# Splitting the down-projection weights into high and low parts with an accumulating DMA

A Trainium2 kernel in Tile, reviewed for correctness before it was run.

## The reference

~~~python
import math
import jax, jax.numpy as jnp
from jax import lax
import numpy as np
D_MODEL = 1024
BATCH = 1
SEQ = 512
DEPTH = 2
N_MEM = 256
HEAD_DIM = 64
N_MEM_HEADS = 4
MEM_WIDTH = N_MEM_HEADS * HEAD_DIM
CONV_WIDTH = D_MODEL - MEM_WIDTH
CONV_K = 3
N_Q_HEADS = CONV_WIDTH // HEAD_DIM
N_KV_HEADS = 4
GROUP = N_Q_HEADS // N_KV_HEADS
Q_WIDTH = N_Q_HEADS * HEAD_DIM
KV_WIDTH = N_KV_HEADS * HEAD_DIM
A_PROJ = 3 * CONV_WIDTH + MEM_WIDTH
B_PROJ = Q_WIDTH + MEM_WIDTH
WINDOW = 128
BLOCK = 128
REL_BUCKETS = 32
REL_MAX_DIST = 128
D_FF = ((8 * D_MODEL + 3 * 256 - 1) // (3 * 256)) * 256
N_A = DEPTH // 2
N_B = DEPTH - N_A
EPS = 1e-5
kernel_name = 'yoco_shortconv_swa_sink_hybrid'
def rmsnorm(x, g):
    x32 = x.astype(jnp.float32)
    y = x32 * lax.rsqrt(jnp.mean(x32 * x32, axis=-1, keepdims=True) + EPS)
    return (y * g.astype(jnp.float32)).astype(x.dtype)
def _rel_bucket(dist):
    max_exact = REL_BUCKETS // 2
    d = jnp.maximum(dist, 1).astype(jnp.float32)
    large = max_exact + (jnp.log(d / max_exact) / math.log(REL_MAX_DIST / max_exact)
                         * (REL_BUCKETS - max_exact)).astype(jnp.int32)
    large = jnp.minimum(large, REL_BUCKETS - 1)
    return jnp.where(dist < max_exact, dist, large)
def _band_geometry(n_blocks):
    qi = jnp.arange(BLOCK, dtype=jnp.int32)[:, None]
    kj = jnp.arange(2 * BLOCK, dtype=jnp.int32)[None, :]
    dist = qi + BLOCK - kj
    in_window = (dist >= 0) & (dist < WINDOW)
    first = (jnp.arange(n_blocks) == 0)[:, None, None]
    mask = in_window[None] & ~(first & (kj[None] < BLOCK))
    bucket = _rel_bucket(jnp.maximum(dist, 0))
    return mask, bucket
def _band(t):
    bsz, s = t.shape[0], t.shape[1]
    tb = t.reshape(bsz, s // BLOCK, BLOCK, N_KV_HEADS, HEAD_DIM)
    prev = jnp.concatenate([jnp.zeros_like(tb[:, :1]), tb[:, :-1]], axis=1)
    return jnp.concatenate([prev, tb], axis=2)
def _short_conv(u, b_gate, c_gate, w):
    v = c_gate * u
    s = v.shape[1]
    vp = jnp.pad(v, ((0, 0), (CONV_K - 1, 0), (0, 0)))
    conv = w[0] * vp[:, 0:s] + w[1] * vp[:, 1:s + 1] + w[2] * vp[:, 2:s + 2]
    return b_gate * conv
def _swa_sinks(q, k_band, v_band, sinks, rel_bias, mask, bucket):
    bsz, s, _ = q.shape
    nb = s // BLOCK
    qb = q.reshape(bsz, nb, BLOCK, N_KV_HEADS, GROUP, HEAD_DIM)
    logits = jnp.einsum('bnqhgd,bnjhd->bnhgqj', qb, k_band).astype(jnp.float32) * (HEAD_DIM ** -0.5)
    bias = jnp.transpose(rel_bias.astype(jnp.float32)[bucket], (2, 0, 1))
    bias = bias.reshape(N_KV_HEADS, GROUP, BLOCK, 2 * BLOCK)
    logits = jnp.where(mask[None, :, None, None], logits + bias, -jnp.inf)
    sink = sinks.astype(jnp.float32).reshape(N_KV_HEADS, GROUP, 1, 1)
    m = jnp.maximum(jnp.max(logits, axis=-1, keepdims=True), sink)
    p = jnp.exp(logits - m)
    denom = jnp.sum(p, axis=-1, keepdims=True) + jnp.exp(sink - m)
    probs = (p / denom).astype(v_band.dtype)
    out = jnp.einsum('bnhgqj,bnjhd->bnqhgd', probs, v_band)
    return out.reshape(bsz, s, Q_WIDTH)
def _mem_attention(q_mem, mem_k, mem_v):
    bsz, s = q_mem.shape[0], q_mem.shape[1]
    logits = jnp.einsum('bshd,bmhd->bhsm', q_mem, mem_k).astype(jnp.float32) * (HEAD_DIM ** -0.5)
    probs = jax.nn.softmax(logits, axis=-1).astype(mem_v.dtype)
    return jnp.einsum('bhsm,bmhd->bshd', probs, mem_v).reshape(bsz, s, MEM_WIDTH)
def setup_inputs(seed: int = 0) -> dict:
    key = jax.random.key(seed)
    ks = jax.random.split(key, 20)
    def nrm(k, shape, scale):
        return jax.random.normal(k, shape, jnp.float32) * scale
    def gain(k, shape):
        return 1.0 + nrm(k, shape, 0.05)
    return {
        'x': nrm(ks[0], (BATCH, SEQ, D_MODEL), 1.0),
        'mem': nrm(ks[1], (BATCH, N_MEM, D_MODEL), 1.0),
        'norm_mix': gain(ks[2], (DEPTH, D_MODEL)),
        'norm_ffn': gain(ks[3], (DEPTH, D_MODEL)),
        'a_w_in': nrm(ks[4], (N_A, D_MODEL, A_PROJ), D_MODEL ** -0.5),
        'a_conv_w': nrm(ks[5], (N_A, CONV_K, CONV_WIDTH), CONV_K ** -0.5),
        'a_w_out': nrm(ks[6], (N_A, CONV_WIDTH + MEM_WIDTH, D_MODEL), (CONV_WIDTH + MEM_WIDTH) ** -0.5),
        'kv_norm': gain(ks[7], (D_MODEL,)),
        'w_kv': nrm(ks[8], (D_MODEL, 2 * KV_WIDTH), D_MODEL ** -0.5),
        'b_w_q': nrm(ks[9], (N_B, D_MODEL, B_PROJ), D_MODEL ** -0.5),
        'b_sinks': nrm(ks[10], (N_B, N_Q_HEADS), 0.5),
        'b_w_out': nrm(ks[11], (N_B, Q_WIDTH + MEM_WIDTH, D_MODEL), (Q_WIDTH + MEM_WIDTH) ** -0.5),
        'rel_bias': nrm(ks[12], (REL_BUCKETS, N_Q_HEADS), 0.5),
        'mem_norm': gain(ks[13], (D_MODEL,)),
        'w_mem_kv': nrm(ks[14], (DEPTH, D_MODEL, 2 * MEM_WIDTH), D_MODEL ** -0.5),
        'w_gate': nrm(ks[15], (DEPTH, D_MODEL, D_FF), D_MODEL ** -0.5),
        'w_up': nrm(ks[16], (DEPTH, D_MODEL, D_FF), D_MODEL ** -0.5),
        'w_down': nrm(ks[17], (DEPTH, D_FF, D_MODEL), D_FF ** -0.5),
        'final_norm': gain(ks[18], (D_MODEL,)),
    }
def reference(x, mem, norm_mix, norm_ffn, a_w_in, a_conv_w, a_w_out, kv_norm, w_kv,
              b_w_q, b_sinks, b_w_out, rel_bias, mem_norm, w_mem_kv, w_gate, w_up, w_down,
              final_norm):
    bsz, s, _ = x.shape
    mask, bucket = _band_geometry(s // BLOCK)
    mem_n = rmsnorm(mem, mem_norm)
    k_band = None
    v_band = None
    for i in range(DEPTH):
        if i == N_A:
            kv = rmsnorm(x, kv_norm) @ w_kv
            k, v = jnp.split(kv, 2, axis=-1)
            k_band = _band(k.reshape(bsz, s, N_KV_HEADS, HEAD_DIM))
            v_band = _band(v.reshape(bsz, s, N_KV_HEADS, HEAD_DIM))
        mem_kv = mem_n @ w_mem_kv[i]
        mk, mv = jnp.split(mem_kv, 2, axis=-1)
        mk = mk.reshape(bsz, N_MEM, N_MEM_HEADS, HEAD_DIM)
        mv = mv.reshape(bsz, N_MEM, N_MEM_HEADS, HEAD_DIM)
        h = rmsnorm(x, norm_mix[i])
        if i < N_A:
            proj = h @ a_w_in[i]
            u, b_gate, c_gate, q_mem = jnp.split(
                proj, [CONV_WIDTH, 2 * CONV_WIDTH, 3 * CONV_WIDTH], axis=-1)
            y_tok = _short_conv(u, b_gate, c_gate, a_conv_w[i])
            w_out = a_w_out[i]
        else:
            j = i - N_A
            proj = h @ b_w_q[j]
            q, q_mem = jnp.split(proj, [Q_WIDTH], axis=-1)
            y_tok = _swa_sinks(q, k_band, v_band, b_sinks[j], rel_bias, mask, bucket)
            w_out = b_w_out[j]
        y_mem = _mem_attention(q_mem.reshape(bsz, s, N_MEM_HEADS, HEAD_DIM), mk, mv)
        x = x + jnp.concatenate([y_tok, y_mem], axis=-1) @ w_out
        h = rmsnorm(x, norm_ffn[i])
        x = x + (jax.nn.silu(h @ w_gate[i]) * (h @ w_up[i])) @ w_down[i]
    return rmsnorm(x, final_norm)
_drawn_inputs = setup_inputs
def setup_inputs(seed=0):
    import zlib
    import numpy as np
    out = dict(_drawn_inputs(seed))
    spreads = {}
    factors = {'kv_norm': 6.881, 'b_sinks': 8.0, 'mem_norm': 8.0}
    for name, (base, spread) in spreads.items():
        noise = np.random.default_rng([zlib.crc32(name.encode()), seed]).standard_normal(out[name].shape)
        drawn = base * np.exp(spread * noise) if base else spread * noise
        out[name] = __import__('jax').numpy.asarray(drawn.astype(out[name].dtype))
    for name, factor in factors.items():
        out[name] = (out[name] * factor).astype(out[name].dtype)
    return out
~~~

## The kernel before

This version passed the check below.

~~~python
import math
from contextlib import ExitStack
import concourse.bass as bass
import concourse.tile as tile
from concourse import mybir
from concourse.masks import make_identity
from concourse._compat import with_exitstack
F32 = mybir.dt.float32
FR = mybir.dt.float32r
AF = mybir.ActivationFunctionType
ALU = mybir.AluOpType
AX = mybir.AxisListType
P = 128
D = 1024
S = 512
KD = D // P
N_MEM = 256
HD = 64
N_MEM_HEADS = 4
N_Q_HEADS = 12
N_KV_HEADS = 4
GROUP = N_Q_HEADS // N_KV_HEADS
CONV_WIDTH = 768
NCH = CONV_WIDTH // P
CONV_K = 3
WINDOW = 128
REL_BUCKETS = 32
REL_MAX_DIST = 128
D_FF = 2816
KF = D_FF // P
EPS = 1e-5
SCALE = HD ** -0.5
BIG = -1.0e30
NB = S // P
ORDER_A = (0, 1, 2, 6, 3, 7, 4, 5)
ORDER_B = (6, 7, 0, 1, 2, 3, 4, 5)
HEAD_STEPS, QUERY_STEPS, SOFTMAX_STEPS, SPLIT_STEPS = 2, 3, 7, 3
AHEAD = 2
WARM = 7
G_MIX0, G_MIX1, G_FFN0, G_FFN1, G_KV, G_MEM, G_FIN = (8 * i for i in range(7))
C_CONV = 56
C_SINK = C_CONV + NCH * CONV_K
N_SMALL = C_SINK + N_Q_HEADS
@with_exitstack
def yoco_kernel(ctx: ExitStack, tc: tile.TileContext, io: dict):
    nc = tc.nc
    const = ctx.enter_context(tc.tile_pool(name="const", bufs=1))
    slots = ctx.enter_context(tc.tile_pool(name="slots", bufs=6))
    wraw = ctx.enter_context(tc.tile_pool(name="wraw", bufs=2))
    wspl = ctx.enter_context(tc.tile_pool(name="wspl", bufs=3))
    tmp = ctx.enter_context(tc.tile_pool(name="tmp", bufs=3))
    psum = ctx.enter_context(tc.tile_pool(name="psum", bufs=8, space=bass.MemoryType.PSUM))
    def slot(name, dt=F32, n=S):
        t = slots.tile([P, S], dt, tag="s", name=name)
        return t if n == S else t[:, :n]
    def wide(name, dt=FR):
        return slots.tile([P, 2, S], dt, tag="d", name=name, bufs=31)
    def probs(name):
        t = slots.tile([P, 2, S], F32, tag="p", name=name, bufs=3)
        return t.rearrange("p a (b j) -> p (a b) j", j=256)
    def pair_of(name):
        t = wide(name)
        return t[:, 0, :], t[:, 1, :]
    def ps(name):
        return psum.tile([P, 512], F32, tag="ps", name=name)
    def mm3(out, w, x, first, last):
        nc.tensor.matmul(out, lhsT=w[0], rhs=x[0], start=first, stop=False)
        nc.tensor.matmul(out, lhsT=w[0], rhs=x[1], start=False, stop=False)
        nc.tensor.matmul(out, lhsT=w[1], rhs=x[0], start=False, stop=last)
    def split(src, hi, lo):
        nc.scalar.copy(out=hi, in_=src)
        nc.vector.tensor_tensor(out=lo, in0=src, in1=hi.bitcast(F32), op=ALU.subtract)
    def scaled_split(src, g, hi, lo):
        nc.scalar.activation(hi, src, AF.Copy, scale=g)
        nc.vector.scalar_tensor_tensor(out=lo, in0=src, scalar=g, in1=hi.bitcast(F32),
                                       op0=ALU.mult, op1=ALU.subtract)
        return hi, lo
    small = const.tile([P, N_SMALL], F32, name="small")
    nc.scalar.dma_start(out=small, in_=io["small"])
    ident = const.tile([P, P], F32, name="ident")
    make_identity(nc, ident)
    ones = const.tile([P, P], F32, name="ones")
    nc.vector.memset(ones, 1.0)
    mhalf = const.tile([P, 4], F32, name="mhalf")
    nc.vector.memset(mhalf, -0.5)
    loaded = const.tile([P, 1], F32, name="loaded")
    nc.scalar.activation(loaded, ones[:, 0:1], AF.Square)
    warm = ps("warm")
    for i in range(WARM):
        nc.tensor.matmul(warm[:, :P], lhsT=ones, rhs=ones, start=True, stop=True)
    def gain(c, k):
        return small[:, c + k:c + k + 1]
    def weight_order():
        def mem_kv(i):
            yield from (io["w_mem_k"][i, m] for m in range(2))
            yield from (io["w_mem_v"][i, c] for c in range(2))
        def out(w0, w1):
            yield from (w0[k] for k in range(4))
            yield from (w1[m] for m in range(4))
        def ffn(i):
            for f in range(KF):
                yield io["w_gate"][i, f]
                yield io["w_up"][i, f]
            for m in range(KD):
                for c in range(0, KF, 8):
                    yield io["w_down"][i, m][:, c * P:min(c + 8, KF) * P]
        yield from (io["a_w0"][k] for k in range(KD))
        yield from (io["a_w_in"][2 + i] for i in range(3))
        yield from (io["a_w_in"][5 + i] for i in range(3))
        yield from mem_kv(0)
        yield from (io["a_w_in"][i] for i in (0, 1, 8, 9, 10))
        yield from mem_kv(1)
        yield from (io["a_w_in"][i] for i in (11, 12, 13))
        yield from out(io["a_w_out0"], io["a_w_out"])
        yield from ffn(0)
        yield from (io["b_w_q"][NCH + m] for m in range(2))
        yield from (io["w_k"][m] for m in range(2))
        yield from (io["w_v"][c] for c in range(2))
        yield from (io["b_w_q"][m] for m in range(NCH))
        yield from out(io["b_w_out0"], io["b_w_out"])
        yield from ffn(1)
    def weight_stream():
        def load(n, src):
            w = src.shape[-1]
            raw = wraw.tile([P, D], F32, tag="raw", name=f"raw{n}")[:, :w]
            hi = wspl.tile([P, D], FR, tag="whi", name=f"whi{n}")[:, :w]
            lo = wspl.tile([P, D], FR, tag="wlo", name=f"wlo{n}")[:, :w]
            if n == 0:
                for c in range(0, w, 256):
                    nc.sync.dma_start(out=raw[:, c:c + 256], in_=src[:, c:c + 256])
                    split(raw[:, c:c + 256], hi[:, c:c + 256], lo[:, c:c + 256])
                return hi, lo
            nc.sync.dma_start(out=raw, in_=src)
            split(raw, hi, lo)
            return hi, lo
        ready = []
        for n, src in enumerate(weight_order()):
            ready.append(load(n, src))
            if len(ready) > AHEAD:
                yield ready.pop(0)
        yield from ready
    weights = weight_stream()
    def cols(w, k, n=P):
        return tuple(t[:, k * n:(k + 1) * n] for t in w)
    class Background:
        def __init__(self):
            self.now, self.items, self.heads, self.n, self.next_head = 0, [], [], 0, 0
        def after(self, steps, fn):
            self.n += 1
            self.items.append((self.now + steps, self.n, fn))
            self.items.sort(key=lambda i: i[:2])
        def tick(self):
            self.now += 1
            while self.items and self.items[0][0] <= self.now:
                self.items.pop(0)[2]()
            if self.heads and self.now >= max(self.next_head, self.heads[0][0]):
                self.next_head = max(self.next_head + HEAD_STEPS, self.now + HEAD_STEPS - 0.5)
                self.heads.pop(0)[1]()
        def until(self, done):
            while not done():
                self.tick()
    bg = Background()
    x = [const.tile([P, S], F32, name=f"x{k}") for k in range(KD)]
    class Norm:
        def __init__(self, name, n=S, split_last=False):
            self.name, self.n, self.ready, self.split_last = name, n, 0, split_last
            self.acc = tmp.tile([P, n], F32, tag=f"sqacc{n}", name=f"sqa_{name}", bufs=1)
            self.row = tmp.tile([P, n], F32, tag=f"rb{n}", name=f"rb_{name}", bufs=1)
            self.col = const.tile([P, 4], F32, name=f"rcol_{name}")
            self.parts, self.row_psum = {}, {}
        def add(self, src, k, t0=0, t1=None):
            t1 = self.n if t1 is None else t1
            if k == 0:
                nc.scalar.activation(self.acc, src, AF.Square)
                return
            sq = slot(f"sq_{self.name}{k}_{t0}", F32, t1 - t0)
            nc.scalar.activation(sq, src, AF.Square)
            if k < KD - 1 or not self.split_last:
                nc.gpsimd.tensor_tensor(out=self.acc, in0=self.acc, in1=sq, op=ALU.add)
            if k == KD - 1:
                self.parts[t0] = (sq, t1)
        def column(self, t0=0):
            sq, t1 = self.parts[t0]
            nt, name = (t1 - t0) // P, f"{self.name}{t0}"
            pss = ps(f"ss_{name}")
            for t in range(nt):
                parts = (self.acc[:, t0:t1], sq) if self.split_last else (self.acc[:, t0:t1],)
                for i, a in enumerate(parts):
                    nc.tensor.matmul(pss[:, t:t + 1], lhsT=a[:, t * P:(t + 1) * P], rhs=ones[:, 0:1],
                                     start=i == 0, stop=i == len(parts) - 1)
            r = self.col[:, t0 // P:t1 // P]
            nc.vector.tensor_scalar(out=r, in0=pss[:, :nt], scalar1=1.0 / D, scalar2=EPS,
                                    op0=ALU.mult, op1=ALU.add)
            self.last = nc.gpsimd.tensor_tensor(out=r, in0=r, in1=mhalf[:, :nt], op=ALU.pow).ins
        def finish(self, t0=0, copied=True):
            t1 = self.parts[t0][1]
            pb = ps(f"rb_{self.name}{t0}")[:, :t1 - t0]
            for t in range(t0, t1, P):
                nc.tensor.transpose(out=pb[:, t - t0:t - t0 + P], in_=self.col[:, t // P:t // P + 1].broadcast_to([P, P]),
                                    identity=ident)
            self.row_psum[t0] = pb
            if copied:
                nc.scalar.copy(out=self.row[:, t0:t1], in_=pb)
            self.ready = t1
        def later(self, first, second, t0=0):
            bg.after(first, lambda: self.column(t0))
            bg.after(second, lambda: self.finish(t0))
    def project(xg, name, nk=KD):
        acc = ps(f"p_{name}")
        for k in range(nk):
            if k % 8 == 0:
                w = next(weights)
            mm3(acc, cols(w, k % 8), xg[k], k == 0, k == nk - 1)
            if k % 2 == 1:
                bg.tick()
        return acc
    def times_r(acc, norm, name, scale=None):
        bg.until(lambda: norm.ready == S)
        t = slot(name)
        if scale is None:
            nc.vector.tensor_tensor(out=t, in0=acc, in1=norm.row, op=ALU.mult)
        else:
            nc.vector.scalar_tensor_tensor(out=t, in0=acc, scalar=scale, in1=norm.row, op0=ALU.mult, op1=ALU.mult)
        return t
    def stack_k(src, dst, n, off):
        for e in range(2):
            s_ = src[e * HD:(e + 1) * HD]
            d = dst[e]
            own = slice(e * HD, (e + 1) * HD)
            oth = slice((1 - e) * HD, (2 - e) * HD)
            nc.scalar.copy(out=d[own, 0, off:off + n], in_=s_)
            nc.scalar.copy(out=d[oth, 0, off:off + n], in_=s_)
            hi = d[own, 0, off:off + n].bitcast(F32)
            nc.vector.tensor_tensor(out=d[own, 1, off:off + n], in0=s_, in1=hi, op=ALU.subtract)
            nc.vector.tensor_tensor(out=d[oth, 1, off:off + n], in0=s_, in1=hi, op=ALU.subtract)
    def stack_q(t, name):
        out = pair_of(name)
        for e in range(2):
            q = out[e]
            own = slice(e * HD, (e + 1) * HD)
            oth = slice((1 - e) * HD, (2 - e) * HD)
            nc.scalar.copy(out=q[own], in_=t[own])
            nc.vector.tensor_tensor(out=q[oth], in0=t[own], in1=q[own].bitcast(F32), op=ALU.subtract)
        return out
    def stack_v(src, dst):
        vv = dst.rearrange("p (h two d) -> p h two d", two=2, d=HD)
        sv = src.rearrange("p (h d) -> p h d", d=HD)
        nc.scalar.copy(out=vv[:, :, 0, :], in_=sv)
        nc.vector.tensor_tensor(out=vv[:, :, 1, :], in0=sv, in1=vv[:, :, 0, :].bitcast(F32), op=ALU.subtract)
    def small_tile(name):
        return tmp.tile([P, NB], F32, tag=name.split("_")[0], name=name)
    def transposed(p, name, parts):
        out = []
        for c, part in enumerate(parts):
            n = len(part) * P
            pt = ps(f"pt_{name}_{c}")
            for i, piece in enumerate(part):
                nc.tensor.transpose(out=pt[:, i * P:(i + 1) * P], in_=piece, identity=ident)
            hi, lo = pair_of(f"pt_{name}_{c}")
            split(pt[:, :n], hi[:, :n], lo[:, :n])
            out.append((hi, lo))
        return out
    def gather(pv, pair, e, name):
        lo = slot(f"avlo_{name}")[:HD]
        nc.scalar.copy(out=lo, in_=pv[HD:P])
        nc.vector.tensor_tensor(out=pair[e * HD:(e + 1) * HD], in0=pv[0:HD], in1=lo, op=ALU.add)
    ycat = [None] * KD
    def finish_pair(k, pair, name):
        hi, lo = pair_of(f"yp_{name}")
        split(pair, hi, lo)
        ycat[k] = (hi, lo)
    def add_pair(k, head, name):
        state = {}
        def start(e):
            if e == 0:
                state["pair"] = slot(f"y_{name}")
            s2 = head(e, state["pair"])
            def second():
                s3 = s2()
                def third():
                    s3()
                    if e == 1:
                        finish_pair(k, state["pair"], name)
                bg.after(SPLIT_STEPS, third)
            bg.after(SOFTMAX_STEPS, second)
        bg.heads += [(bg.now + QUERY_STEPS, lambda e=e: start(e)) for e in range(2)]
    def mem_head(q, kst, vst, h, norm, pair, e, name):
        p = probs(f"pm_{name}")
        mx, neg, den, rs = (small_tile(f"{t}_{name}") for t in ("mx", "neg", "den", "rs"))
        lgs = []
        for c in range(2):
            lg = ps(f"lg_{name}_{c}")
            for b in range(2):
                qb = q[:, (2 * c + b) * P:(2 * c + b + 1) * P]
                for z in range(2):
                    nc.tensor.matmul(lg[:, b * 256:(b + 1) * 256], lhsT=qb, rhs=kst[:, z, :N_MEM],
                                     start=z == 0, stop=z == 1)
            lv = lg.rearrange("p (b j) -> p b j", j=256)
            lgs.append(lv)
            nc.vector.tensor_reduce(out=mx[:, 2 * c:2 * c + 2], in_=lv, axis=AX.X, op=ALU.max)
        nc.vector.tensor_scalar(out=rs, in0=norm.col, scalar1=SCALE, scalar2=None, op0=ALU.mult)
        nc.vector.scalar_tensor_tensor(out=neg, in0=mx, scalar=-1.0, in1=rs, op0=ALU.mult, op1=ALU.mult)
        for b in range(NB):
            nc.scalar.activation(p[:, b, :], lgs[b // 2][:, b % 2, :], AF.Exp, bias=neg[:, b:b + 1],
                                 scale=rs[:, b:b + 1], accum_out=den[:, b:b + 1])
        nc.vector.reciprocal(out=den, in_=den)
        nc.gpsimd.tensor_tensor(out=p, in0=p, in1=den.unsqueeze(2).broadcast_to([P, NB, 256]), op=ALU.mult)
        def second():
            pt = transposed(p, name, [[p[:, b, c * P:(c + 1) * P] for b in range(NB)] for c in range(2)])
            def third():
                pv = ps(f"pv_{name}")
                for c in range(2):
                    v = vst[c][:, h * P:(h + 1) * P]
                    for z in range(2):
                        nc.tensor.matmul(pv, lhsT=v, rhs=pt[c][z], start=c == 0 and z == 0, stop=c == 1 and z == 1)
                gather(pv, pair, e, name)
            return third
        return second
    memn = []
    nM = Norm("m", N_MEM)
    def mem_load():
        raws = []
        for c in range(2):
            m = wide(f"mem{c}", F32).rearrange("p a b -> p (a b)")
            nc.sync.dma_start(out=m, in_=io["memT"][c])
            raws += [m[:, k * N_MEM:(k + 1) * N_MEM] for k in range(4)]
        for k in range(KD):
            nM.add(raws[k], k)
        return raws
    def mem_scale():
        nM.finish()
        for k in range(KD):
            nc.vector.tensor_tensor(out=raws[k], in0=raws[k], in1=nM.row, op=ALU.mult)
            if k % 2 == 0:
                both = wide(f"memn{k}")
            part = both[:, k % 2, :]
            memn.append(scaled_split(raws[k], gain(G_MEM, k), part[:, :N_MEM], part[:, N_MEM:]))
    def mem_kv(i):
        kst = []
        for m in range(2):
            both = wide(f"mk{i}_{m}").rearrange("p a (z n) -> p a z n", z=2)
            kst += [both[:, e] for e in range(2)]
            w = next(weights)
            acc = ps(f"mk{i}_{m}")
            for k in range(KD):
                mm3(acc[:, :N_MEM], cols(w, k), memn[k], k == 0, k == KD - 1)
                if k == 3:
                    bg.tick()
            stack_k(acc[:, :N_MEM], kst[2 * m:2 * m + 2], N_MEM, 0)
            bg.tick()
        acc = [ps(f"mv{i}_{t}") for t in range(2)]
        for c in range(2):
            w = next(weights)
            for k in range(4):
                for t in range(2):
                    xk = tuple(q[:, t * P:(t + 1) * P] for q in memn[4 * c + k])
                    mm3(acc[t][:, :256], xk, cols(w, k, 256), c == 0 and k == 0, c == 1 and k == 3)
                if k % 2:
                    bg.tick()
        vst = pair_of(f"mvs{i}")
        for t in range(2):
            stack_v(acc[t][:, :256], vst[t])
        return kst, vst
    def add_mem_pair(q, kv, m, norm, name):
        def head(e, pair):
            h = 2 * m + e
            return mem_head(q[e], kv[0][h], kv[1], h, norm, pair, e, f"{name}{h}")
        add_pair(NCH + m, head, f"{name}_{m}")
    def conv(j, block):
        u = times_r(block(0), nA, f"u{j}")
        b = times_r(block(1), nA, f"b{j}")
        c = times_r(block(2), nA, f"c{j}")
        nc.gpsimd.tensor_tensor(out=u, in0=c, in1=u, op=ALU.mult)
        cw = C_CONV + j * CONV_K
        nc.scalar.activation(c, u, AF.Copy, scale=small[:, cw + 2:cw + 3])
        for i in (1, 2):
            nc.vector.scalar_tensor_tensor(out=c[:, i:], in0=u[:, :S - i], scalar=small[:, cw + 2 - i:cw + 3 - i],
                                           in1=c[:, i:], op0=ALU.mult, op1=ALU.add)
        nc.gpsimd.tensor_tensor(out=b, in0=b, in1=c, op=ALU.mult)
        hi, lo = pair_of(f"yc{j}")
        split(b, hi, lo)
        ycat[j] = (hi, lo)
    def channels(j):
        conv(j, lambda i: project(xg, f"cv{j}_{i}"))
    xg = []
    nA = Norm("a")
    first = [ps(f"first{m}") for m in range(6)]
    for k in range(KD):
        nc.sync.dma_start(out=x[k], in_=io["xT"][k])
        hi, lo = pair_of(f"xa_{k}")
        if k == 0:
            nc.vector.tensor_scalar(out=hi, in0=x[k], scalar1=gain(G_MIX0, k), scalar2=None, op0=ALU.mult)
            nc.vector.scalar_tensor_tensor(out=lo, in0=x[k], scalar=gain(G_MIX0, k), in1=hi.bitcast(F32),
                                           op0=ALU.mult, op1=ALU.subtract)
        else:
            scaled_split(x[k], gain(G_MIX0, k), hi, lo)
        xg.append((hi, lo))
        w = next(weights)
        for m in range(6):
            mm3(first[m], cols(w, m), xg[k], k == 0, k == KD - 1)
        nA.add(x[k], k)
    nA.later(2, 6)
    raws = mem_load()
    first_c2 = project(xg, "cv2_0")
    bg.until(lambda: nA.ready == S)
    for j in range(2):
        conv(j, lambda i: first[3 * j + i])
    bg.after(2, nM.column)
    bg.after(6, mem_scale)
    conv(2, lambda i: project(xg, f"cv2_{i}") if i else first_c2)
    channels(3)
    kv = mem_kv(0)
    for m in range(2):
        add_mem_pair(stack_q(project(xg, f"qa{m}"), f"qa{m}"), kv, m, nA, "ma")
    channels(4)
    mkv1 = mem_kv(1)
    channels(5)
    def residual(m, acc, norm, g, name):
        nc.vector.tensor_tensor(out=x[m], in0=acc, in1=x[m], op=ALU.add)
        xs = scaled_split(x[m], gain(g, m), *pair_of(f"{name}_{m}"))
        norm.add(x[m], m)
        return xs
    def out_proj(order, norm, g, name):
        acc = [ps(f"{name}{m}") for m in range(4)]
        for k in range(KD):
            if k % 2 == 0:
                w = next(weights)
            bg.until(lambda: ycat[order[k]] is not None)
            for m in range(4):
                mm3(acc[m], cols(w, 4 * (k % 2) + m), ycat[order[k]], k == 0, k == KD - 1)
                if m % 2:
                    bg.tick()
        xg = [residual(m, acc[m], norm, g, f"x{name}") for m in range(4)]
        y = [ycat[k] for k in order]
        for m in range(4, KD):
            xg.append(residual(m, project(y, f"{name}{m}"), norm, g, f"x{name}"))
        norm.later(4, 8)
        return xg
    def ffn_up(i, xg, norm):
        h = []
        for f in range(KF):
            pg = project(xg, f"g{i}_{f}")
            if f == 0:
                pu = project(xg, f"u{i}_{f}")
            t = times_r(pg, norm, f"fg{i}_{f}")
            nc.scalar.activation(t, t, AF.Silu)
            if f > 0:
                pu = project(xg, f"u{i}_{f}")
            u = times_r(pu, norm, f"fu{i}_{f}")
            nc.gpsimd.tensor_tensor(out=u, in0=t, in1=u, op=ALU.mult)
            hi, lo = pair_of(f"h{i}_{f}")
            split(u, hi, lo)
            h.append((hi, lo))
        return h
    def ffn_down(i, h, norm, g):
        return [residual(m, project(h, f"d{i}_{m}", KF), norm, g, f"xd{i}") for m in range(KD)]
    nF = Norm("fa")
    xg = out_proj(ORDER_A, nF, G_FFN0, "oa")
    h = ffn_up(0, xg, nF)
    nB = Norm("b")
    xg = ffn_down(0, h, nB, G_MIX1)
    nB.later(3, 6)
    xkv = []
    for k in range(KD):
        bg.after(1 + k, lambda k=k: xkv.append(scaled_split(x[k], gain(G_KV, k), *pair_of(f"xkv_{k}"))))
    NR = 383
    onehot = slots.tile([P, 256], F32, tag="bias", name="onehot", bufs=2)[:REL_BUCKETS, :WINDOW]
    nc.scalar.dma_start(out=onehot, in_=io["onehot"])
    rel = const.tile([REL_BUCKETS, N_Q_HEADS], F32, name="rel")
    nc.scalar.dma_start(out=rel, in_=io["rel_bias"])
    pr = ps("prel")
    nc.tensor.matmul(pr[:N_Q_HEADS, :WINDOW], lhsT=rel, rhs=onehot, start=True, stop=True)
    relv = const.tile([N_Q_HEADS, NR + 1], F32, name="relv")
    nc.gpsimd.memset(relv, BIG)
    nc.vector.tensor_copy(out=relv[:, P:P + WINDOW], in_=pr[:N_Q_HEADS, :WINDOW])
    drel = tc.dram_tile([N_Q_HEADS, NR + 1], F32, name="drel")
    nc.scalar.dma_start(out=drel, in_=relv)
    PITCH = N_Q_HEADS * (NR + 1)
    drep = tc.dram_tile([P, PITCH], F32, name="drep")
    nc.scalar.dma_start(out=drep, in_=drel.rearrange("h n -> (h n)").unsqueeze(0).broadcast_to([P, PITCH]))
    def bias_tile(h):
        t = slots.tile([P, 256], F32, tag="bias", name=f"bias{h}", bufs=2)
        src = bass.AP(tensor=drep.tensor, offset=drep.offset + h * (NR + 1) + P - 1, ap=[[PITCH - 1, P], [1, 256]])
        nc.scalar.dma_start(out=t, in_=src)
        return t
    ycat[:] = [None] * KD
    for m in range(2):
        add_mem_pair(stack_q(project(xg, f"qmb{m}"), f"qmb{m}"), mkv1, m, nB, "mb")
    bg.until(lambda: len(xkv) == KD)
    kst, vst = [], []
    def keys(m):
        kst.extend(wide(f"k_{2 * m + e}") for e in range(2))
        t = times_r(project(xkv, f"k{m}"), nB, f"kf{m}")
        stack_k(t, kst[2 * m:], S, 0)
    def values():
        acc = [ps(f"v{t}") for t in range(NB)]
        for c in range(2):
            w = next(weights)
            for k in range(4):
                for t in range(NB):
                    xk = tuple(q[:, t * P:(t + 1) * P] for q in xkv[4 * c + k])
                    mm3(acc[t][:, :256], xk, cols(w, k, 256), c == 0 and k == 0, c == 1 and k == 3)
                if (c, k) != (1, 3):
                    bg.tick()
        vst.extend(t for c in range(2) for t in pair_of(f"vs{c}"))
        for t in range(NB):
            f = slot(f"vf{t}", F32, 256)
            nc.scalar.activation(f, acc[t][:, :256], AF.Copy, scale=nB.col[:, t:t + 1])
            stack_v(f, vst[t])
        bg.tick()
    def swa_head(q, h, pair, e):
        g = h // GROUP
        bias = bias_tile(h)
        sink = small[:, C_SINK + h:C_SINK + h + 1]
        p = probs(f"ps_{h}")
        mx, neg, den, es = (small_tile(f"{t}_s{h}") for t in ("mx", "neg", "den", "es"))
        lgs = [ps(f"lgs_{h}_{c}").rearrange("p (b j) -> p b j", j=256) for c in range(2)]
        first = lambda n: P if n == 0 else 0
        for n in range(NB):
            j0 = first(n)
            for z in range(2):
                nc.tensor.matmul(lgs[n // 2][:, n % 2, j0:], lhsT=q[:, n * P:(n + 1) * P],
                                 rhs=kst[g][:, z, (n - 1) * P + j0:(n + 1) * P], start=z == 0, stop=z == 1)
        for n in range(NB):
            j0 = first(n)
            nc.vector.tensor_tensor_reduce(out=p[:, n, j0:], in0=lgs[n // 2][:, n % 2, j0:], in1=bias[:, j0:], scale=1.0,
                                           scalar=sink, op0=ALU.add, op1=ALU.max, accum_out=mx[:, n:n + 1])
        nc.vector.tensor_scalar(out=neg, in0=mx, scalar1=-1.0, scalar2=None, op0=ALU.mult)
        for b in range(NB):
            own = p[:, b, P if b == 0 else 0:]
            nc.scalar.activation(own, own, AF.Exp, bias=neg[:, b:b + 1], accum_out=den[:, b:b + 1])
        nc.scalar.activation(es, neg, AF.Exp, bias=sink)
        nc.vector.tensor_tensor(out=den, in0=den, in1=es, op=ALU.add)
        nc.vector.reciprocal(out=den, in_=den)
        nc.gpsimd.tensor_tensor(out=p[:, 0, P:], in0=p[:, 0, P:], in1=den[:, 0:1].broadcast_to([P, P]), op=ALU.mult)
        nc.gpsimd.tensor_tensor(out=p[:, 1:, :], in0=p[:, 1:, :],
                                in1=den[:, 1:].unsqueeze(2).broadcast_to([P, NB - 1, 256]), op=ALU.mult)
        def second():
            pieces = [[p[:, j, P:]] + ([p[:, j + 1, :P]] if j + 1 < NB else []) for j in range(NB)]
            pt = transposed(p, f"s{h}", [pieces[0] + pieces[1], pieces[2] + pieces[3]])
            def third():
                pv = ps(f"pvs_{h}")
                for i, (j, z) in enumerate(((0, 0), (0, 1), (2, 0), (2, 1), (1, 0), (1, 1), (3, 0), (3, 1))):
                    n = min(2, NB - j) * P
                    nc.tensor.matmul(pv[:, j * P:j * P + n], lhsT=vst[j][:, g * P:(g + 1) * P],
                                     rhs=pt[j // 2][z][:, (j % 2) * 256:(j % 2) * 256 + n], start=i == 0, stop=i == 7)
                gather(pv, pair, e, f"s{h}")
            return third
        return second
    def add_swa_pair(m, q):
        add_pair(m, lambda e, pair: swa_head(q[e], 2 * m + e, pair, e), f"s_{m}")
    for m in range(2):
        keys(m)
    values()
    for m in range(NCH):
        add_swa_pair(m, stack_q(times_r(project(xg, f"qb{m}"), nB, f"qf{m}", SCALE), f"qb{m}"))
    nF = Norm("fb")
    xg = out_proj(ORDER_B, nF, G_FFN1, "ob")
    h = ffn_up(1, xg, nF)
    nE = Norm("e", split_last=True)
    for m in range(KD - 1):
        acc = project(h, f"d1_{m}", KF)
        nc.vector.tensor_tensor(out=x[m], in0=acc, in1=x[m], op=ALU.add)
        nE.add(x[m], m)
    m, H = KD - 1, S // 2
    def output(t0, c):
        o = wide(f"o{c}_{t0}", F32).rearrange("p a (b j) -> p (a b) j", j=H)
        for i in range(4):
            k = 4 * c + i
            nc.vector.scalar_tensor_tensor(out=o[:, i], in0=x[k][:, t0:t0 + H], scalar=gain(G_FIN, k),
                                           in1=nE.row_psum[t0], op0=ALU.mult, op1=ALU.mult)
            if i % 2:
                nc.sync.dma_start(out=io["out"][k - 1:k + 1, :, t0:t0 + H].rearrange("k p t -> p k t"),
                                  in_=o[:, i - 1:i + 1])
    def behind(ins, fn, *args):
        with tc.issue_after(ins):
            fn(*args)
    acc = {t0: ps(f"d1_{m}_{t0}")[:, :H] for t0 in (0, H)}
    w = {0: next(weights)}
    def half(c, t0):
        for k in range(8 * c, min(8 * c + 8, KF)):
            mm3(acc[t0], cols(w[c], k % 8), tuple(a[:, t0:t0 + H] for a in h[k]), k == 0, k == KF - 1)
    def close(t0):
        nc.vector.tensor_tensor(out=x[m][:, t0:t0 + H], in0=acc[t0], in1=x[m][:, t0:t0 + H], op=ALU.add)
        nE.add(x[m][:, t0:t0 + H], m, t0, t0 + H)
        bg.after(1, lambda: nE.column(t0))
        bg.after(2, lambda: nE.finish(t0, copied=False))
        bg.after(2, lambda: output(t0, 0))
        bg.after(4, lambda: behind(nE.last, output, t0, 1))
    half(0, 0)
    half(0, H)
    w.update({c: next(weights) for c in (1, 2)})
    half(1, 0)
    half(2, 0)
    close(0)
    half(1, H)
    bg.tick()
    half(2, H)
    bg.tick()
    close(H)
    bg.until(lambda: not bg.items)
def _layout(inp):
    import numpy as np
    def blocks(w):
        k, m = w.shape
        return np.ascontiguousarray(w.reshape(k // P, P, m // P, P).transpose(2, 1, 0, 3).reshape(m // P, P, k))
    def rows(w, halves=2):
        k, m = w.shape
        return np.ascontiguousarray(
            w.reshape(halves, k // P // halves, P, m).transpose(0, 2, 1, 3).reshape(halves, P, k // P // halves * m))
    def out_blocks(w, order):
        w = w.reshape(KD, P, D)[list(order)]
        w0 = w[:, :, :D // 2].reshape(KD // 2, 2, P, D // 2).transpose(0, 2, 1, 3).reshape(KD // 2, P, D)
        return np.ascontiguousarray(w0), blocks(w[:, :, D // 2:].reshape(D, D // 2))
    def vec(g):
        return g.reshape(-1, P).T
    a = {n: np.asarray(v) for n, v in inp.items()}
    win = a["a_w_in"][0]
    part = lambda i, j: win[:, i * CONV_WIDTH + j * P:i * CONV_WIDTH + (j + 1) * P]
    first = np.concatenate([part(i, j) for j in range(2) for i in range(3)], axis=1)
    rest = np.concatenate([win[:, 3 * CONV_WIDTH:]] + [part(i, j) for j in range(2, NCH) for i in range(3)], axis=1)
    nm, nf = a["norm_mix"], a["norm_ffn"]
    conv = a["a_conv_w"][0].reshape(CONV_K, NCH, P).transpose(2, 1, 0).reshape(P, NCH * CONV_K)
    small = np.concatenate(
        [vec(g) for g in (nm[0], nm[1], nf[0], nf[1], a["kv_norm"], a["mem_norm"], a["final_norm"])]
        + [conv, np.broadcast_to(a["b_sinks"][0][None], (P, N_Q_HEADS))], axis=1)
    dist = WINDOW - 1 - np.arange(WINDOW)
    big = 16 + (np.log(np.maximum(dist, 1) / 16) / math.log(REL_MAX_DIST / 16) * 16).astype(np.int32)
    bucket = np.where(dist < 16, dist, np.minimum(big, REL_BUCKETS - 1))
    wa, wb = out_blocks(a["a_w_out"][0], ORDER_A), out_blocks(a["b_w_out"][0], ORDER_B)
    wkv, wm = a["w_kv"], a["w_mem_kv"]
    return {
        "xT": np.ascontiguousarray(a["x"][0].T.reshape(KD, P, S)),
        "memT": rows(a["mem"][0].T),
        "small": np.ascontiguousarray(small),
        "onehot": (np.arange(REL_BUCKETS)[:, None] == bucket[None]).astype(np.float32),
        "rel_bias": np.ascontiguousarray(a["rel_bias"]),
        "a_w0": np.ascontiguousarray(first.reshape(KD, P, 768)),
        "a_w_in": blocks(rest),
        "a_w_out0": wa[0],
        "a_w_out": wa[1],
        "b_w_q": blocks(a["b_w_q"][0]),
        "b_w_out0": wb[0],
        "b_w_out": wb[1],
        "w_k": blocks(wkv[:, :256]),
        "w_v": rows(wkv[:, 256:]),
        "w_mem_k": np.stack([blocks(wm[i][:, :256]) for i in range(2)]),
        "w_mem_v": np.stack([rows(wm[i][:, 256:]) for i in range(2)]),
        "w_gate": np.stack([blocks(a["w_gate"][i]) for i in range(2)]),
        "w_up": np.stack([blocks(a["w_up"][i]) for i in range(2)]),
        "w_down": np.stack([blocks(a["w_down"][i]) for i in range(2)]),
    }
def kernel(**inputs):
    import numpy as np
    import concourse.bacc as bacc
    from concourse.bass_utils import run_bass_kernel_spmd
    arrays = _layout(inputs)
    nc = bacc.Bacc("TRN2", target_bir_lowering=False, num_devices=1)
    io = {n: nc.dram_tensor(f"in_{n}", v.shape, mybir.dt.from_np(v.dtype), kind="ExternalInput").ap()
          for n, v in arrays.items()}
    io["out"] = nc.dram_tensor("out_T", (KD, P, S), F32, kind="ExternalOutput").ap()
    with tile.TileContext(nc) as tc:
        yoco_kernel(tc, io)
    r = run_bass_kernel_spmd(nc, [{f"in_{n}": v for n, v in arrays.items()}], core_ids=[0])
    out = np.asarray(r.results[0]["out_T"]).reshape(D, S)
    return np.ascontiguousarray(out.T)[None]
~~~

## The change

Each weight block becomes a float32r high part and a float32r residual, so that three matmuls give near-fp32 accuracy. For the `w_down` blocks, the change takes the residual subtraction off VectorE. ScalarE writes the rounded high part and then its negation into `lo`, and a GpSimd-issued DMA adds the original weights from DRAM onto `lo`, leaving `src - hi`. All other weight blocks keep the old `split`.

~~~diff
--- before.py
+++ after.py
@@ -102,9 +102,9 @@
                 yield io["w_gate"][i, f]
                 yield io["w_up"][i, f]
             for m in range(KD):
                 for c in range(0, KF, 8):
-                    yield io["w_down"][i, m][:, c * P:min(c + 8, KF) * P]
+                    yield io["w_down"][i, m][:, c * P:min(c + 8, KF) * P], "down"
         yield from (io["a_w0"][k] for k in range(KD))
         yield from (io["a_w_in"][2 + i] for i in range(3))
         yield from (io["a_w_in"][5 + i] for i in range(3))
         yield from mem_kv(0)
@@ -119,9 +119,9 @@
         yield from (io["b_w_q"][m] for m in range(NCH))
         yield from out(io["b_w_out0"], io["b_w_out"])
         yield from ffn(1)
     def weight_stream():
-        def load(n, src):
+        def load(n, src, kind):
             w = src.shape[-1]
             raw = wraw.tile([P, D], F32, tag="raw", name=f"raw{n}")[:, :w]
             hi = wspl.tile([P, D], FR, tag="whi", name=f"whi{n}")[:, :w]
             lo = wspl.tile([P, D], FR, tag="wlo", name=f"wlo{n}")[:, :w]
@@ -130,13 +130,19 @@
                     nc.sync.dma_start(out=raw[:, c:c + 256], in_=src[:, c:c + 256])
                     split(raw[:, c:c + 256], hi[:, c:c + 256], lo[:, c:c + 256])
                 return hi, lo
             nc.sync.dma_start(out=raw, in_=src)
-            split(raw, hi, lo)
+            if kind == "down":
+                nc.scalar.copy(out=hi, in_=raw)
+                nc.scalar.activation(lo, hi.bitcast(F32), AF.Copy, scale=-1.0)
+                nc.gpsimd.dma_start(out=lo, in_=src, accum_op=ALU.add)
+            else:
+                split(raw, hi, lo)
             return hi, lo
         ready = []
         for n, src in enumerate(weight_order()):
-            ready.append(load(n, src))
+            src, kind = src if isinstance(src, tuple) else (src, None)
+            ready.append(load(n, src, kind))
             if len(ready) > AHEAD:
                 yield ready.pop(0)
         yield from ready
     weights = weight_stream()
~~~

## The check

The check is the build for the chip, then a run in the instruction-level simulator with its race detector on. The run must end, and the outputs must be finite and agree with the reference within bounds. The ways it can end:

A. it passes
B. a data race: two accesses to the same memory (SBUF, PSUM or DRAM) that nothing orders, a PSUM bank conflict among them
C. a semaphore race: a wait that different increments can meet, or an increment or clear that is not ordered with a wait and can change what the wait sees
D. deadlock or hang: instructions wait on each other for ever, whether the build finds the cycle, the simulator stops, or the run times out
E. NaN or inf turns up in an output or on the way
F. wrong values: finite, but they differ from the reference by more than the check allows
G. a read of memory that was never written or still holds another tile's data, or an access out of bounds
H. the build refuses the kernel: no space, an operand or instruction that the hardware rules do not allow, or a check of the builder such as low-precision accumulation
I. the chip stops the program with an error

## The review, before the run

**Dtype of the accumulating DMA (least trusted).** `nc.gpsimd.dma_start(out=lo, in_=src, accum_op=ALU.add)` has an F32 source and an FR destination, so one DMA both casts and accumulates. The Trainium skill's page "DMA: Bandwidth & Descriptors" says that a float32r destination always casts, and that cast and accumulate each require the GpSimd path. This DMA is on that path. No page forbids the combination, but none shows it working, so a builder refusal is the main risk.

**Order of cast and add.** If the sum is formed in fp32 and then stored, `lo = src - hi`. That residual lies below half a unit of `hi`'s last place, so it needs only the low bits of the fp32 mantissa. Storing it as float32r should lose little or nothing, as in the old VectorE subtract. If the source were rounded before the add, it would equal `hi` and `lo` would be zero. The down projection would then have single-term weight accuracy, a finite error that a tight bound could catch. Adding first is the more natural meaning.

**Who writes and reads `lo`.**
- ScalarE writes all `w` columns with `nc.scalar.activation(lo, hi.bitcast(F32), AF.Copy, scale=-1.0)`.
- The DMA then reads and rewrites the same columns, and the matmuls in `mm3` read them.
- Tile sees a write after a write on one tile, so the DMA waits for ScalarE. It also sees a read after a write, so TensorE waits for the full DMA completion.
- The accumulate's hidden read of `lo` is covered by the same wait and never sees unwritten bytes.
- Each DMA names each element once, and no two in-flight accumulates share a tile.

**`hi` and `raw`.** ScalarE writes `hi` from `raw`, then reads it for the negation. Negating an already rounded value is exact. `raw` now has one reader, and its release depends on that reader. `src` is an external input that nothing writes.

**Slots.** `whi` and `wlo` have three buffers each, and `AHEAD = 2` keeps at most three loads outstanding when one is yielded. Load n+3 reuses the slot of load n, whose matmuls are already traced. The first write of `wlo` moves from VectorE to ScalarE for these blocks, but order within the tag follows the code.

**Deadlock.** The GpSimd queue now stalls until ScalarE has written `lo`. ScalarE in turn waits on `raw` and on older matmuls. Every one of these precedes the DMA in trace order, so no cycle forms with the GpSimd multiplies or the norm additions. The tail's last `next(weights)` calls only drain `ready`.

**Shapes.** `KF = 22` gives chunks of 1024, 1024 and 768 columns. `raw`, `hi` and `lo` are all cut to `w`, matching `src`. A row is at most 1024 elements, below the 2048-element compute limit on the same DMA page. There are 2 × 8 × 3 = 48 such DMAs, each with 128 contiguous rows of at most 4 KiB, so descriptors are few.

**SBUF space.** These are the first explicit DMAs on the GpSimd queue here. Summing the pools gives about 207 KiB per partition: 31 × 4 KiB for `d`, 24 KiB for `wspl`, 16 KiB for `x`, 12 KiB each for `s` and `p`, 8 KiB for `wraw`, and the rest small. The skill's "SBUF — State Buffer" page puts usable space at about 208 KiB after the descriptor scratch, so the rings should fit. The change adds no tile.

**Generator plumbing.** Only the `w_down` yields are tuples. `src, kind = src if isinstance(src, tuple) else (src, None)` unpacks both forms. The `n == 0` path is an `a_w0` block and is unaffected.

**PSUM and float32r typing.** PSUM use is unchanged. Both writers of `lo` use the FR type, so a check that float32r matmul operands come from rounding writers should still hold.

**Semaphores.** Tile generates them all, and no manual wait or increment was added.

Chances: A 58%, B 3%, C 1%, D 3%, E 1%, F 13%, G 2%, H 18%, I 1%.

Forecast: A.

## The result

The version passed the check. It also gave the right result on a Trainium2 chip.

## Which parts matter

Each of these was run through the same check:

- the change without its part at lines 106 to 106 (from `yield io["w_down"][i, m][:, c * P:min(c + 8, KF) * P]`) of the kernel before: passed the check
- the change without its part at lines 134 to 134 (from `split(raw, hi, lo)`) of the kernel before: passed the check

## Why

The change gives `w_down` blocks a second route to the same pair `hi`, `lo`. The full version passed the check and was right on a Trainium2 chip. Its three doubtful points are the DMA itself, the order around `lo`, and the numbers.

**The DMA.** `nc.gpsimd.dma_start(out=lo, in_=src, accum_op=ALU.add)` reads F32 from DRAM and adds into an FR tile. Accumulating and casting both belong to DMAs issued from GpSimd, and this one is issued there. The build accepted the combination, so it is legal here. The same line on `nc.sync` would break the rule that accumulation is for GpSimd-issued DMAs only (not run).

**Order around `lo`.** In code order, `nc.scalar.copy(out=hi, in_=raw)` comes first. Next is `nc.scalar.activation(lo, hi.bitcast(F32), AF.Copy, scale=-1.0)`, then the DMA, then the third matmul in `mm3`, which reads `w[1]`. The accumulate is a read and a later write of `lo`. Both must follow the negation and precede the matmul.

The accesses to `lo` all fall in one tile, the matmuls reading 128-column slices of what the other two write, so Tile derives the waits. The race detector found nothing. With the DMA traced before the negation, the accumulate would first read a `lo` that nothing had written in that load. The negation would then overwrite the sum with `-hi` (not run).

**Reuse.** `wlo` has three buffers, so load n+3 takes the slot of load n. `if len(ready) > AHEAD:` with `AHEAD = 2` yields block n after load n+2. Load n+3 is traced only at the following `next(weights)`, after the matmuls on block n.

The tail calls `next(weights)` for the last two blocks together. Both are already loaded by then and come from `yield from ready`. The new ScalarE write into a reused `lo` therefore waits for work earlier in code, the old block's matmuls included, and the GpSimd DMA waits for that write. None of these waits points forward in code, and the run ended without a deadlock.

**Numbers.** `hi` is already rounded to FR, so its negation stores exactly. If the add is formed before the store, `lo` becomes `src - hi`, the residual that `split` computed on VectorE. Leaving out `scale=-1.0` would give `lo = src + hi`, and `hi + lo` would be about three times the weight. Leaving out `accum_op` would give about twice the weight. Both errors would be finite (not run).

**Shapes and plumbing.** `raw`, `hi` and `lo` are cut to `w = src.shape[-1]`, which is 1024, 1024 and 768 columns for `KF = 22`. The DMA's two sides therefore match. `src, kind = src if isinstance(src, tuple) else (src, None)` handles both tagged and plain items.

**The partial runs.** Without the tag at line 106, `kind` is never `"down"`. Without the part at line 134, `split` serves every block. Both variants fall back to the old arithmetic, and both passed. They show that the two parts tolerate each other's absence. They do not exercise the accumulate; only the full version does.

**What is not settled.** No run compared `lo` with the exact residual, and the bounds of the check are not shown. A `lo` rounded differently, or even one of zero, is not strictly excluded by a pass. Whether the change makes the kernel faster is also not shown.

## On a chip

A simulator pass alone would leave open whether the chip's accumulating DMA adds in fp32 before it stores as float32r, and whether its read and write of `lo` stay ordered under real timing. Here the same version also gave the right result on a Trainium2 chip, so neither made the output wrong there; this rests on the stated result and does not show how `lo` itself was rounded. Repeated runs, other inputs and speed rest on nothing shown.

## The review in hindsight

The forecast was right. The deciding step was tracing `lo` through ScalarE's negation, the accumulate and `mm3`. The review noted there that the accumulate's hidden read falls under the same wait as its write. Counting slots against `AHEAD = 2` closed the reuse question.

There is one real weakness, in the paragraph on the order of cast and add. "Adding first is the more natural meaning" is a preference, not a check. No line of the kernel and no stated rule fixes when the DMA rounds to float32r. The review was right to leave weight on F for this reason, and on H for the unproven combination of cast and accumulate.

It could have worked out the cost of the bad case: how large the error would be if `lo` were zero in the down projections only. That would have shown how much of F to keep. Its remark on legality was sound: it found the engine right for both features and said that their combination was unproven.

## What to carry to other kernels

When a subtraction moves into an accumulating DMA, check that it is issued from GpSimd, since accumulation and casting are both restricted to that path. Treat the accumulate as a read and a later write of its destination: the seed must be written before it, and every reader must wait for its full completion. Check the sign and exactness of the seed. When two partial variants both fall back to the old code, only the full run is evidence for the new path.
